# A change to a kernel

A Trainium2 kernel in Tile for eight cores. Each change is traced through the code before it is run; then its result is given, and at the end why.

## The inputs

From the reference program:

~~~python
D_MODEL = 1024
BATCH = 1
SEQ = 256
DEPTH = 2
HEAD_DIM = 64
N_GROUPS = 4
GROUP_WIDTH = D_MODEL // N_GROUPS
GROUP_HEADS = GROUP_WIDTH // HEAD_DIM
MIX_WIDTH = N_GROUPS * GROUP_WIDTH
IN_COLS = 9 * GROUP_WIDTH
MOBA_BLOCK = 256
MOBA_TOPK = 3
MOBA_QCHUNK = 16
DILATED_CFGS = ((128, 1), (512, 4), (2048, 16))
BAND = 128
CONV_WIDTH = 31
FFN_CONV_WIDTH = 3
D_FF = 2816
N_MEM = 256
ROPE_THETA = 10000.0
EPS = 1e-6
ATTN_SCALE = HEAD_DIM ** -0.5
kernel_name = 'hybrid_moba_dilated_conformer_block'
_drawn_inputs = setup_float32
def setup_float32(seed: int = 0) -> dict:
    key = jax.random.key(0)
    ks = jax.random.split(key, 24)
    f32 = jnp.float32
    def nrm(k, shape, scale):
        return jax.random.normal(k, shape, f32) * scale
    def gain(k, shape):
        return 1.0 + 0.02 * jax.random.normal(k, shape, f32)
    return {
        'x': nrm(ks[0], (BATCH, SEQ, D_MODEL), 1.0),
        'mem': nrm(ks[1], (BATCH, N_MEM, D_MODEL), 1.0),
        'norm_mix': gain(ks[2], (DEPTH, D_MODEL)),
        'w_in': nrm(ks[3], (DEPTH, D_MODEL, IN_COLS), D_MODEL ** -0.5),
        'q_norm_a': gain(ks[4], (DEPTH, HEAD_DIM)),
        'k_norm_a': gain(ks[5], (DEPTH, HEAD_DIM)),
        'q_norm_b': gain(ks[6], (DEPTH, HEAD_DIM)),
        'k_norm_b': gain(ks[7], (DEPTH, HEAD_DIM)),
        'q_norm_m': gain(ks[8], (DEPTH, HEAD_DIM)),
        'k_norm_m': gain(ks[9], (DEPTH, HEAD_DIM)),
        'mem_norm': gain(ks[10], (DEPTH, D_MODEL)),
        'w_mem_kv': nrm(ks[11], (DEPTH, D_MODEL, 2 * GROUP_WIDTH), D_MODEL ** -0.5),
        'conv_w': nrm(ks[12], (DEPTH, CONV_WIDTH, GROUP_WIDTH), CONV_WIDTH ** -0.5),
        'conv_b': nrm(ks[13], (DEPTH, GROUP_WIDTH), 0.02),
        'conv_ln_g': gain(ks[14], (DEPTH, GROUP_WIDTH)),
        'conv_ln_b': nrm(ks[15], (DEPTH, GROUP_WIDTH), 0.02),
        'w_conv_out': nrm(ks[16], (DEPTH, GROUP_WIDTH, GROUP_WIDTH), GROUP_WIDTH ** -0.5),
        'out_norm': gain(ks[17], (DEPTH, MIX_WIDTH)),
        'w_out': nrm(ks[18], (DEPTH, MIX_WIDTH, D_MODEL), MIX_WIDTH ** -0.5),
        'norm_ffn': gain(ks[19], (DEPTH, D_MODEL)),
        'w_up': nrm(ks[20], (DEPTH, D_MODEL, 2 * D_FF), D_MODEL ** -0.5),
        'ffn_conv_w': nrm(ks[21], (DEPTH, FFN_CONV_WIDTH, 2 * D_FF), FFN_CONV_WIDTH ** -0.5),
        'ffn_conv_b': nrm(ks[22], (DEPTH, 2 * D_FF), 0.02),
        'w_down': nrm(ks[23], (DEPTH, D_FF, D_MODEL), D_FF ** -0.5),
    }
def setup_float32(seed=0):
    import zlib
    import numpy as np
    out = dict(_drawn_inputs(seed))
    spreads = {}
    factors = {'q_norm_a': 7.508,
     'k_norm_a': 6.61,
     'q_norm_b': 7.186,
     'k_norm_b': 6.813,
     'q_norm_m': 5.41,
     'k_norm_m': 5.119,
     'mem_norm': 3.676,
     'conv_ln_g': 4.91,
     'conv_ln_b': 5.162,
     'out_norm': 2.747,
     'norm_ffn': 3.852,
     'ffn_conv_b': 3.697}
    for name, (base, spread) in spreads.items():
        noise = np.random.default_rng([zlib.crc32(name.encode()), seed]).standard_normal(out[name].shape)
        drawn = base * np.exp(spread * noise) if base else spread * noise
        out[name] = __import__('jax').numpy.asarray(drawn.astype(out[name].dtype))
    for name, factor in factors.items():
        out[name] = (out[name] * factor).astype(out[name].dtype)
    return out
def setup_inputs():
    return {k: jnp.asarray(v).astype(jnp.bfloat16) for k, v in setup_float32(0).items()}
~~~

## The kernel

This version passes the check below. Parts that the changes do not touch are left out, as marked.

~~~python
import numpy as np
import ml_dtypes
from concourse import mybir
import concourse.bass as bass
AF = mybir.ActivationFunctionType
ALU = mybir.AluOpType
AX = mybir.AxisListType
ET = mybir.EngineType
f32 = mybir.dt.float32
f16 = mybir.dt.float16
bf = mybir.dt.bfloat16
GROUPS = [list(range(8))]
EPS = 1e-6
# ... lines 14 to 20 left out
def _tables():
# ... lines 22 to 31 left out
    bias = []
# ... lines 33 to 41 left out
    return np.ascontiguousarray(cs), np.stack(bias), pick.astype(ml_dtypes.bfloat16)
def kernel(tc, ins, outs):
    nc = tc.nc
    V, S, P, T, D = nc.vector, nc.scalar, nc.gpsimd, nc.tensor, nc.sync
    cs_np, bias_np, pick_np = _tables()
    cs_d = nc.inline_tensor(cs_np, name="rope_cs")
# ... lines 48 to 53 stand in the diff
    def dma(out, in_, eng=None):
        i = (eng or D).dma_start(out=out, in_=in_)
        for g in gate[0] or ():
            tc.add_manual_dep(i.ins, g.ins.name, mybir.DependencyInfo(mybir.DependencyClass.Sync, mybir.DependencyReason.DATA), reason="order")
        return i
    pid = nc.partition_id()
    selfcol = pid * 64 + (pid // 4) * 512
    memcol = (pid % 4) * 64
    with tc.sbuf_pool(name="sb", bufs=1) as sb, tc.psum_pool(name="pp", bufs=1) as pp, \
            tc.manual_schedule(engines={ET.PE, ET.DVE, ET.Activation}):
        cnt = [0]
        def ps(bank, shape, dt=f32):
            cnt[0] += 1
            n = int(np.prod(shape[1:]))
            t = pp.tile([128, 512 if dt == f32 else 1024], dt, name=f"bank{bank}_{cnt[0]}", tag=f"bank{bank}")
            v = t[0 : shape[0], 0:n]
            if len(shape) == 3:
                v = v.rearrange("p (a b) -> p a b", a=shape[1])
            elif len(shape) == 4:
                v = v.rearrange("p (a b c) -> p a b c", a=shape[1], b=shape[2])
            return v
        def st(shape, dt, name):
            cnt[0] += 1
            return sb.tile(shape, dt, name=f"{name}_{cnt[0]}")
        def sc(shape, dt, name, bufs=1):
            cnt[0] += 1
            return sb.tile(shape, dt, name=f"{name}_{cnt[0]}", tag=name, bufs=bufs)
# ... lines 81 to 87 left out
        def bc_mid(ap, k):
            return ap.unsqueeze(1).to_broadcast([ap.shape[0], k, ap.shape[1]])
        def bc_in(ap, n):
            return ap.unsqueeze(2).to_broadcast([ap.shape[0], ap.shape[1], n])
        act = S.activation
        xm = st([64, 1024], bf, "xm")
        xs = st([128, 2, 1024], bf, "xs")
        idb = st([128, 128], bf, "idb")
        hcon = st([128, 3, 128], f16, "hcon")
        idh, cen0, cen1 = hcon[:, 0, :], hcon[:, 1, :], hcon[:, 2, :]
        cvm = st([16, 2, 128], bf, "cvm")
        cv = st([86, 2, 128], bf, "cv")
        gr = st([6, 2, 64], bf, "gr")
# ... lines 101 to 106 stand in the diff
        wcv = [st([128, 8, 512], bf, f"wcv{l}") for l in range(2)]
        wco = [st([128, 2, 256], bf, f"wco{l}") for l in range(2)]
        wo = [st([128, 8, 1024], bf, f"wo{l}") for l in range(2)]
        woc = [st([128, 2, 1024], bf, f"woc{l}") for l in range(2)]
        wup = [st([128, 8, 704], bf, f"wup{l}") for l in range(2)]
        wdn = [st([128, 3, 1024], bf, f"wdn{l}") for l in range(2)]
        def load_self(l, js=range(4)):
            for j in js:
                src = (selfcol, selfcol + 256, memcol + 2048, selfcol + 512)[j]
                dma(w4[l][:, :, 64 * j : 64 * j + 64],
                    ins["w_in"][l][:, bass.ds(src, 64)].rearrange("(k p) c -> p k c", p=128))
        def load_kv(l, js=range(2)):
            for j in js:
                dma(wkv[l][:, :, 64 * j : 64 * j + 64],
                    ins["w_mem_kv"][l][:, bass.ds(memcol + 256 * j, 64)].rearrange("(k p) c -> p k c", p=128))
# ... lines 122 to 128 left out
        def load_out_conv(l):
            dma(woc[l][:], ins["w_out"][l][512:768, :].rearrange("(k p) c -> p k c", p=128))
        def load_out(l, part):
            w = ins["w_out"][l]
            if part < 2:
                dma(wo[l][0:64, 4 * part : 4 * part + 4, :], w[256 * part : 256 * part + 256, :].rearrange("(k p) c -> p k c", p=64))
            else:
                dma(wo[l][64:128, 0:4, :], w[768:1024, :].rearrange("(k p) c -> p k c", p=64))
        def load_up(l, j):
            dma(wup[l][:, :, 352 * j : 352 * j + 352],
                ins["w_up"][l][:, bass.ds(pid * 352 + 2816 * j, 352)].rearrange("(k p) c -> p k c", p=128))
# ... lines 140 to 152 stand in the diff
            lambda: dma(pick[:], pick_d[bass.ds(pid // 4, 1)].rearrange("o a b c -> (o a) b c")),
            lambda: dma(csT[:], cs_d[:]),
            lambda: dma(hcon[:], idh_d[:].rearrange("p (a b) -> p a b", a=3)),
            lambda: dma(cv[18:20, :, :], ins["conv_b"].rearrange("l (r p) -> r l p", p=128)),
            lambda: dma(cv[24:86, :, :], ins["conv_w"].rearrange("l j (t p) -> (j t) l p", p=128)),
            lambda: dma(cv[20:22, :, :], ins["conv_ln_g"].rearrange("l (r p) -> r l p", p=128)),
            lambda: dma(cv[22:24, :, :], ins["conv_ln_b"].rearrange("l (r p) -> r l p", p=128)),
            lambda: dma(cv[16:18, :, :], on[:, 512:768].rearrange("l (r p) -> r l p", p=128)),
            lambda: dma(cv[0:8, :, :], ins["norm_ffn"].rearrange("l (r p) -> r l p", p=128)),
# ... lines 162 to 167 stand in the diff
            for f in small[:n]:
# ... lines 169 to 187 stand in the diff
        eps1, eps256 = eps[:, 0:1], eps[:, 1:2]
        ones = st([128, 128], bf, "ones")
        P.memset(ones[:], 2.0 ** -10)
        ones18 = st([128, 128], bf, "ones18")
        P.memset(ones18[:], 2.0 ** -18)
        onesf = st([128, 128], f32, "onesf")
        P.memset(onesf[:], 1.0)
        on256 = st([128, 128], bf, "on256")
        P.memset(on256[:], 2.0 ** -8)
        d1 = st([128, 128], bf, "d1")
        P.memset(d1[:], 0.0)
        P.memset(d1[0:64, 0:64], 2.0 ** -8)
        P.memset(d1[64:128, 64:128], 2.0 ** -8)
# ... lines 201 to 209 stand in the diff
        snd = st([128, 8, 32], f16, "snd")
        P.memset(snd[64:128, :, :], 0.0)
        def hview(key, i):
            t = hts[key][i]
            return t[:, :, 32:288] if key == "m" else t[:]
        def hk(key, k):
            return hview(key, k // 4)[:, k % 4, :]
        def warm(bank, n):
            p = ps(bank, [128, 4, 128])
            for _ in range(n):
                T.matmul(p, ones[:], bc_mid(ones[:], 4), start=True, stop=True)
# ... lines 221 to 226 stand in the diff
        gmix = st([128, 2, 8], f32, "gmix")
        V.tensor_scalar(gmix[:], gp0[:, :, 0:8], 1.0 / 16, None, ALU.mult)
        gmem = st([128, 2, 8], f32, "gmem")
        V.tensor_copy(gmem[:], gp0[:, :, 8:16])
        ssx = st([128, 2], f32, "ssx")
        junk = sc([128, 8, 4, 32], bf, "part0")
        junk = junk[:].rearrange("p a b c -> p (a b c)")
        xmT_p = ps(6, [128, 8, 64], bf)
        xps = [ps(h, [128, 4, 256], bf) for h in range(2)]
        mhT = st([128, 8, 256], f16, "mhT")
        xT = st([128, 8, 32], f32, "xT")
        idf = st([128, 128], f32, "idf")
        mh = [st([128, 8, 32], f16, f"mh{l}") for l in range(2)]
        def gather_mem(l):
            with tc.collective(replica_groups=GROUPS, shared_outs=[mhT[:]], sems=1) as cc:
                inc = cc.remote_dma_broadcast_einops(
# ... lines 243 to 286 stand in the diff
        cvT = st([128, 2, 86], f32, "cvT")
        fT = st([128, 2, 3, 8], f32, "fT")
        def start_tabs():
            G = ps(5, [128, 4, 2, 64])
            for j in range(4):
                T.matmul(G[:, j, :, :], pick[:, j, :], gr[:], start=True, stop=True)
            S.copy(Gs[:], G)
            def tabs(l, G):
                sw = bass.AP(G.tensor, G.offset + 64 * l + 32, [list(G.ap[0]), [128, 2], [-32, 2], [1, 32]])
                for t in range(2):
                    V.tensor_tensor(tabA[l][:, t, 0:2, :], G[:, 0:2, l, :], bc_mid(csT[:, t, 0, :], 2), ALU.mult)
# ... lines 298 to 303 left out
        def start_cv():
# ... lines 305 to 308 left out
            V.tensor_scalar(cvT[:, :, 0:8], p[:, :, 0:8], 1.0 / 16, None, ALU.mult)
        def start_fr():
            p2 = ps(7, [128, 2, 3, 8], bf)
            for l in range(2):
                for t in range(3):
                    w = min(128, 352 - 128 * t)
                    T.transpose(p2[0:w, l, t, :], fr[:, l, 128 * t : 128 * t + w], idb[0:8, 0:8])
            V.tensor_copy(fT[:, :, 0:2, :], p2[:, :, 0:2, :])
            V.tensor_copy(fT[0:96, :, 2, :], p2[0:96, :, 2, :])
        C_FFN, C_ON, C_ONC, C_CB, C_LG, C_LB, C_CW = 0, 8, 16, 18, 20, 22, 24
        kmT = [st([64, 256], f16, f"kmT{l}") for l in range(2)]
# ... lines 320 to 328 stand in the diff
                kv = o["kv"]
                kf = o["kf"] = sc([128, 2, 128], f16, "kf")
                S.copy(kf[:], kv)
                sq = sc([128, 2, 64], f32, "ksq")
                V.tensor_tensor(sq[:], kf[:, :, 0:64], kf[:, :, 0:64], ALU.mult)
                o["ss"] = sc([128, 2], f32, "kss")
                V.tensor_reduce(o["ss"][:], sq[:], AX.X, ALU.add)
                rstd(o["ss"][:], o["ss"][:], eps1, 1.0 / 64)
                vmm[l] = kf[:, :, 64:128]
            def norm():
                kn = sc([128, 2, 64], f16, "kn")
                for t in range(2):
                    V.scalar_tensor_tensor(kn[:, t, :], o["kf"][:, t, 0:64], o["ss"][:, t : t + 1], Gs[:, 3, l, :], ALU.mult, ALU.mult)
                kp = ps(b1, [64, 256], f16)
                for t in range(2):
                    T.transpose(kp[:, 128 * t : 128 * t + 128], kn[:, t, :], idh)
                S.copy(kmT[l][:], kp)
            return proj, stats, norm
        def mix(l, x, extra=()):
# ... lines 348 to 350 left out
            def a_proj0():
                o["pq"] = [ps(2 + t, [128, 256]) for t in range(2)]
                for k in range(4):
                    for t in range(2):
                        T.matmul(o["pq"][t], hk("m", k)[:, 128 * t : 128 * t + 128], w4[l][:, k, :], start=(k == 0), stop=False)
            def a_proj1():
                for t in range(2):
                    for k in range(4, 8):
                        T.matmul(o["pq"][t], hk("m", k)[:, 128 * t : 128 * t + 128], w4[l][:, k, :], start=False, stop=(k == 7))
            def a_ms():
                o["e"] = sc([128, 2], f32, "ae")
                if l == 0:
# ... lines 363 to 376 stand in the diff
                sq = o["sq", t] = sc([128, 3, 64], f32, f"asq{t}")
                act(sq[:], qf[:, 0:3, :], AF.Square)
            def a_rope(t):
                qf = o["qf", t]
                t1 = o["t1", t] = sc([128, 3, 64], f16, f"t1{t}")
                V.tensor_tensor(t1[:], qf[:, 0:3, :], tabA[l][:, t, :, :], ALU.mult)
                t2 = o["t2", t] = sc([128, 2, 64], f16, f"t2{t}")
                pa = qf[:, 0:2, :]
                swapped = bass.AP(pa.tensor, pa.offset + 32, [list(pa.ap[0]), [64, 2], [-32, 2], [1, 32]])
# ... lines 386 to 392 left out
            def a_qn(t):
                qn = o["qn", t] = sc([128, 3, 64], f16, f"qn{t}")
                V.tensor_tensor(qn[:], o["t1", t][:], bc_in(o["ss", t][:], 64), ALU.mult)
                o["tp", t] = ps(t, [64, 2, 128], f16)
                for j in range(2):
                    T.transpose(o["tp", t][:, j, :], qn[:, j, :], idh)
                if t == 0:
                    o["tm"] = ps(7, [64, 2, 128], f16)
                T.transpose(o["tm"][:, t, :], qn[:, 2, :], idh)
            def a_v():
# ... lines 403 to 405 left out
            def a_qkT(t):
                if t == 0:
                    o["qT"] = sc([64, 2, 128], f16, "qT")
                    o["kT"] = sc([64, 2, 128], f16, "kT")
                if t == 0:
                    S.copy(o["qT"][:, t, :], o["tp", t][:, 0, :])
                    S.copy(o["kT"][:, t, :], o["tp", t][:, 1, :])
                else:
                    V.tensor_copy(o["qT"][:, t, :], o["tp", t][:, 0, :])
                    V.tensor_copy(o["kT"][:, t, :], o["tp", t][:, 1, :])
# ... lines 416 to 430 stand in the diff
            RNG = ((0, 128), (128, 384), (384, 640))
            def a_max(i):
                a, b = RNG[i]
                lp = o["lp", i]
                if i < 2:
                    V.tensor_tensor_reduce(out=o["lg"][:, a:b], in0=lp, in1=bias[:, a:b], scale=-1.0, scalar=1e38,
                                           op0=ALU.add, op1=ALU.min, accum_out=o["nm"][:, i : i + 1])
                    e = act(o["pr"][:, a:b], o["lg"][:, a:b], AF.Exp, bias=o["nm"][:, i : i + 1], scale=-1.0, accum_out=o["sm"][:, i : i + 1])
                    gate[0] = [e]
                else:
                    V.tensor_reduce(o["nm"][:, 2:3], lp, AX.X, ALU.max, negate=True)
                    act(o["pr"][:, a:b], lp, AF.Exp, bias=o["nm"][:, 2:3], accum_out=o["sm"][:, 2:3])
# ... lines 443 to 445 left out
                V.tensor_scalar(o["pr"][:, a:b], o["pr"][:, a:b], o["ars"][:, i : i + 1], None, ALU.mult)
# ... lines 447 to 453 left out
                    V.tensor_copy(o["pT"][:, a:b, :], o["pt", i])
                else:
                    S.copy(o["pT"][:, a:b, :], o["pt", i])
            def a_pv(i):
                v, pT = o["v"], o["pT"]
# ... lines 459 to 470 left out
            def a_send():
                rcv = o["rcv"] = sc([128, 8, 32], f16, "rcv")
                with tc.collective(replica_groups=GROUPS, shared_outs=[rcv[:]], sems=1) as cc:
                    inc = cc.remote_dma_broadcast_einops(rcv[:], snd[:], remote_sem=cc.sems[0], rearrange="R p S f -> S p R f")
                    cc.wait_inc(cc.sems[0], inc, acquire=[rcv[:]])
            def c_win(i):
                if i == 0:
                    o["win"] = sc([128, 8, 64], f16, "win")
                V.tensor_copy(o["win"][:, 4 * i : 4 * i + 4, :], hts["m"][i][:, :, bass.ds(pid * 32, 64)])
            def c_proj(i):
                if i == 0:
                    o["cp"] = ps(4, [128, 4, 64])
                    o["cmm"] = bank_group()
                for k in range(4 * i, 4 * i + 4):
                    for c in range(4):
# ... lines 486 to 492 stand in the diff
            def c_val():
                v = o["cv"] = sc([128, 2, 64], f32, "cval")
                V.tensor_tensor(v[:], o["cp"][:, 0:2, :], bc_mid(o["rw"][:], 2), ALU.mult)
            def sigmoid(g):
# ... lines 497 to 504 stand in the diff
                V.tensor_tensor(u[:], o["cv"][:], o["g"][:], ALU.mult)
                o["prod"] = sc([128, 62, 32], f16, "prod")
            def c_prod(n):
                j0, j1, eng = TAPS[n]
                ua = o["u"][:]
                cw = cvT[:, l, C_CW : C_CW + 62]
                src = bass.AP(ua.tensor, ua.offset + 2 + j0, [list(ua.ap[0]), [1, j1 - j0], [64, 2], [1, 32]])
                eng.tensor_tensor(
                    o["prod"][:, 2 * j0 : 2 * j1, :].rearrange("p (j t) r -> p j t r", t=2),
                    src,
                    cw[:, 2 * j0 : 2 * j1].rearrange("p (j t) -> p j t", t=2).unsqueeze(3).to_broadcast([128, j1 - j0, 2, 32]),
                    ALU.mult,
                )
            CSUM = (0, 3, 1, 2, 4)
            def c_sum(n):
                if n == 0:
                    o["cz"] = ps(5, [128, 512])
                j0, j1, _ = TAPS[CSUM[n]]
                for j in range(j0, j1):
                    T.matmul(o["cz"][:, 0:64], idh, o["prod"][:, 2 * j : 2 * j + 2, :], start=(n == 0 and j == j0), stop=(n == 4 and j == j1 - 1))
# ... lines 525 to 527 left out
            def c_y():
# ... lines 529 to 542 left out
            def c_ln():
# ... lines 544 to 549 left out
            def c_out():
# ... lines 551 to 559 left out
            def c_mm():
# ... lines 561 to 570 left out
            def c_fin():
# ... lines 572 to 574 left out
            def p_sq():
# ... lines 576 to 589 left out
                rstd(o["rs"][:], gp, eps1)
            def p_mm():
                rs, og = o["rs"], o["og"]
                mx = sc([128, 8, 32], f16, "mx")
                V.tensor_tensor(mx[:, 0:4, :], og[:, 0:4, :], bc_mid(rs[:, 0, :], 4), ALU.mult)
                V.tensor_tensor(mx[0:64, 4:8, :], og[0:64, 4:8, :], bc_mid(rs[0:64, 1, :], 4), ALU.mult)
                o["wp"] = ps(3, [128, 8, 32])
                mm = bank_group()
                for r in range(8):
# ... lines 599 to 657 stand in the diff
        def all_gather(key, h, mo):
            ms = msm if key == "m" else msf
            dst = [hview(key, i).rearrange("p k (R f) -> p k R f", R=8) for i in range(2)]
            outs_ = [t[:] for t in hts[key]] + [ms[:]]
            with tc.collective(replica_groups=GROUPS, shared_outs=outs_, sems=3) as cc:
                inc = []
# ... lines 664 to 674 stand in the diff
            xn = sc([128, 8, 32], f32, "xn", 2)
            sq = sc([128, 8, 32], bf, "nsq")
            h = [sc([128, 4, 32], f16, "h", 4) for _ in range(2)]
# ... lines 678 to 701 stand in the diff
            def up(i, half):
                t, gv = divmod(i, 2)
                w = W[t]
                if half == 0:
                    ups[i] = ps(i % 2, [128, 256])
                c0 = 352 * gv + 128 * t
                for k in range(4 * half, 4 * half + 4):
                    T.matmul(ups[i][0:w, :], wup[l][:, k, c0 : c0 + w], hk("f", k), start=(k == 0), stop=(k == 7))
            def evac(i):
                w = W[i // 2]
                V.tensor_tensor(ub[i][0:w, 2:258], ups[i][0:w, :], msf[0:w, :], ALU.mult)
            def conv(i):
                t, gv = divmod(i, 2)
# ... lines 715 to 721 stand in the diff
                else:
                    hs[t] = sc([128, 256], bf, f"fh{t}")
                    V.scalar_tensor_tensor(hs[t][0:w, :], cps[i][0:w, :], fT[0:w, l, t, 7:8], hs["a", t][0:w, :], ALU.add, ALU.mult)
            S.preload_act_table_set(SILU)
# ... lines 726 to 752 left out
            for b in range(4):
# ... lines 754 to 756 left out
                src = acc[b].rearrange("p k (s r) -> p k s r", s=8)
# ... lines 758 to 761 left out
            with tc.collective(replica_groups=GROUPS, shared_outs=[t[:] for t in rcv], sems=2) as cc:
                inc = []
                for i in range(2):
                    inc.append(cc.remote_dma_broadcast_einops(rcv[i][:], part[i][:], remote_sem=cc.sems[i], rearrange="R p S k f -> S p R k f"))
                for i in range(2):
                    cc.wait_inc(cc.sems[i], inc[i], acquire=[rcv[i][:]])
            in_wait()
            return rcv
        def summed(rcv):
            out = []
            for i in range(2):
                p = ps(i, [128, 4, 32])
                for r in range(8):
                    T.matmul(p, idb[:], rcv[i][:, r, :, :], start=(r == 0), stop=(r == 7))
                out.append(p)
            return out
        def halves(wp):
# ... lines 779 to 805 stand in the diff
        load_self(1)
# ... lines 807 to 816 stand in the diff
        rcv = ffn(0, mem_in_wait)
        x = residual(x, summed(rcv), gmix[:, 1, :], "m")
        load_out_conv(1)
        load_out(1, 1)
        load_out(1, 2)
        load_up(1, 0)
        mn()
        wp, x = mix(1, x)
# ... lines 825 to 832 stand in the diff
                p = ps(2 + i, [128, 2, 128])
                for b in range(2):
                    for q in range(2):
                        c = 64 * i + 32 * q
# ... lines 837 to 839 left out
        full = [xs[64 * i : 64 * i + 64, :, :].rearrange("p a (b c) -> p (a b) c", c=256) for i in range(2)]
        xo = st([128, 2, 128], bf, "xo")
# ... lines 842 to 849 left out
        with tc.collective(replica_groups=GROUPS, shared_outs=full, sems=2) as cc:
            inc = []
            for i in range(2):
                inc.append(cc.remote_dma_broadcast_einops(full[i], xo[64 * i : 64 * i + 64, :, :].rearrange("p a b -> p (a b)"), remote_sem=cc.sems[i], repeat="R p f -> S p R f"))
            for i in range(2):
                cc.wait_inc(cc.sems[i], inc[i], acquire=[full[i]])
# ... lines 856 to 858 left out
~~~

## The check

Each version is built for the chip and then run in the instruction-level simulator with its race detector on. The run must end, and the outputs must be finite and agree with the reference within bounds. A version can fail by a data race, a semaphore race, a deadlock, NaN or inf, wrong values, a read of memory that it has not written, or a refusal by the build. The simulator fills memory that was never written with NaN and refuses most reads of bytes that still belong to an earlier tile. Tile gives a tile its slot at its first write; tiles of one tag take their slots in the order in which the code first writes them, while other ready work may be reordered; a deadlock over slots is found when the kernel is built. The race detector takes semaphore waits and drains, with what follows from them, as order. Queue order serves between TensorE's matmuls and transposes, except in the row-tile case below; on another engine it does not order a compute instruction's write after an earlier compute instruction's read, whatever the distance. It also counts as data races, when nothing orders them, two engines on one PSUM bank and 32-partition quadrant, reads included; two matmuls from different row tiles of one tiling mode into one bank and quadrant; and two Pool instructions in which different Q7 cores both read or both write the same 16 partitions, the cores being counted from each operand's start partition. A wait on an engine's compute instruction covers its earlier compute instructions. Most reads of SBUF or PSUM bytes last written under another tensor's name are refused, padding included.

## Change 1, to the kernel above

~~~diff
--- before.py
+++ after.py
@@ -48,6 +48,10 @@
     bias_d = nc.inline_tensor(bias_np, name="att_bias")
     pick_d = nc.inline_tensor(pick_np, name="gain_pick")
     id_np = np.concatenate([np.eye(128), -np.full((128, 128), 2.0 ** -8), np.eye(128) - 2.0 ** -8], 1)
+    mask_np = np.zeros((128, 40), np.float32)
+    for p in range(128):
+        mask_np[p, [p // 32, 4 + p // 32, 8 + p % 32]] = 1.0
+    mask_d = nc.inline_tensor(mask_np, name="row_masks")
     idb_d = nc.inline_tensor(np.eye(128).astype(ml_dtypes.bfloat16), name="ident_b")
     idh_d = nc.inline_tensor(id_np.astype(np.float16), name="ident_h")
     gate = [None]
@@ -101,6 +105,8 @@
         pick = st([6, 4, 128], bf, "pick")
         csT = st([128, 2, 2, 64], f32, "csT")
         bias = st([128, 384], f32, "bias")
+        masks = st([128, 40], f32, "masks")
+        own8, own32 = masks[:, 0:8], masks[:, 8:40]
         fr = st([8, 2, 352], bf, "fr")
         w4 = [st([128, 8, 256], bf, f"w4{l}") for l in range(2)]
         wkv = [st([128, 8, 128], bf, f"wkv{l}") for l in range(2)]
@@ -140,13 +146,12 @@
         def load_down(l):
             dma(wdn[l][:, 0:2, :], ins["w_down"][l][bass.ds(pid * 352, 256), :].rearrange("(k p) c -> p k c", p=128))
             dma(wdn[l][0:96, 2, :], ins["w_down"][l][bass.ds(pid * 352 + 256, 96), :])
+        dma(idb[:], idb_d[:], S)
         dma(cvm[0:8, :, :], ins["norm_mix"].rearrange("l (r p) -> r l p", p=128), S)
-        dma(idb[:], idb_d[:], S)
         dma(cvm[8:16, :, :], ins["mem_norm"].rearrange("l (r p) -> r l p", p=128), S)
-        dma(xm[32:64, :], ins["mem"][0])
         dma(xs[:, 0, :], ins["x"][0][0:128, :])
         dma(xs[:, 1, :], ins["x"][0][128:256, :])
-        dma(xm[0:32, :], ins["x"][0][bass.ds(pid * 32, 32), :])
+        dma(xm[32:64, :], ins["mem"][0])
         on = ins["out_norm"]
         small = [lambda j=j, nm=nm: dma(gr[j : j + 1, :, :], ins[nm].rearrange("(o l) d -> o l d", o=1)) for j, nm in enumerate(GAINS)]
         small += [
@@ -162,6 +167,7 @@
             lambda: dma(cv[8:16, :, 0:64], on[:, 0:512].rearrange("l (r p) -> r l p", p=64)),
             lambda: dma(cv[8:12, :, 64:128], on[:, 768:1024].rearrange("l (r p) -> r l p", p=64)),
             lambda: dma(cv[12:16, :, 64:128], on[:, 768:1024].rearrange("l (r p) -> r l p", p=64)),
+            lambda: dma(masks[:], mask_d[:]),
             lambda: dma(bias[:], bias_d[bass.ds(pid // 4, 1), :, :].rearrange("a p c -> (a p) c")),
         ]
         def some(n):
@@ -169,19 +175,23 @@
                 f()
             del small[:n]
         S.preload_act_table_set(LNEXP)
-        for j in range(4):
-            load_self(0, (j,))
-            some(2)
-        for j in range(2):
-            load_kv(0, (j,))
-            some(2)
+        load_self(0)
+        some(8)
+        dma(xm[0:32, :], ins["x"][0][bass.ds(pid * 32, 32), :])
+        load_kv(0)
+        some(1)
         load_conv(0, (0,))
-        some(4)
+        some(2)
         load_conv(0, (1,))
-        some(9)
+        some(10)
         load_conv(0, (2,))
         load_out_conv(0)
         load_out(0, 0)
+        for l in range(2):
+            for gv in range(2):
+                off = pid * 352 + 2816 * gv
+                dma(fr[3 * gv : 3 * gv + 3, l, :], ins["ffn_conv_w"][l][:, bass.ds(off, 352)])
+                dma(fr[6 + gv : 7 + gv, l, :], ins["ffn_conv_b"][l : l + 1, bass.ds(off, 352)])
         eps = st([128, 2], f32, "eps")
         P.memset(eps[:, 0:1], EPS)
         P.memset(eps[:, 1:2], EPS / 256)
@@ -201,9 +211,9 @@
         hts = {"m": [st([128, 4, 288], f16, f"htm{h}") for h in range(2)], "f": [st([128, 4, 256], f16, f"htf{h}") for h in range(2)]}
         for h in range(2):
             P.memset(hts["m"][h][:, :, 0:32], 0.0)
-        msm = st([128, 2, 288], f32, "msm")
+        msm = st([128, 9, 34], f32, "msm")
         msf = st([128, 256], f32, "msf")
-        P.memset(msm[:, :, 0:32], 1.0)
+        P.memset(msm[:, 0, :], 1.0)
         ub = [st([128, 258], f16, f"ub{i}") for i in range(6)]
         for i in range(6):
             P.memset(ub[i][:, 0:2], 0.0)
@@ -221,6 +231,7 @@
         def rstd(out, src, bias_ap, scale=1.0):
             act(out, src, AF.Ln, bias=bias_ap, scale=scale)
             act(out, out, AF.Exp, scale=-0.5)
+        warm(5, 5)
         gp0 = ps(7, [128, 2, 16], bf)
         for l in range(2):
             T.transpose(gp0[:, l, :], cvm[:, l, :], idb[0:16, 0:16])
@@ -243,44 +254,45 @@
                     mhT[:].rearrange("p k (R f) -> p k R f", R=8), mh[l][:], remote_sem=cc.sems[0], repeat="R p k f -> S p k R f")
                 cc.wait_inc(cc.sems[0], inc, acquire=[mhT[:]])
         for k in range(8):
+            T.transpose(xps[k // 4][:, k % 4, 0:128], xs[:, 0, 128 * k : 128 * k + 128], idb[:])
+        act(junk, xs[:, 0, :], AF.Square, accum_out=ssx[:, 0:1])
+        for k in range(8):
             T.transpose(xmT_p[:, k, 32:64], xm[32:64, 128 * k : 128 * k + 128], idb[32:64, 32:64])
         sq0 = st([128, 8, 32], bf, "sq0")
         act(sq0[:], xmT_p[:, :, 32:64], AF.Square)
+        for k in range(8):
+            T.transpose(xps[k // 4][:, k % 4, 128:256], xs[:, 1, 128 * k : 128 * k + 128], idb[:])
         mp0 = ps(7, [128, 32])
         for k in range(8):
             T.matmul(mp0, ones[:], sq0[:, k, :], start=(k == 0), stop=(k == 7))
-        for k in range(8):
-            T.transpose(xps[k // 4][:, k % 4, 0:128], xs[:, 0, 128 * k : 128 * k + 128], idb[:])
         rm = st([128, 32], f32, "rm")
         rstd(rm[:], mp0, eps1)
+        for k in range(4):
+            V.tensor_scalar(hk("m", k), xps[0][:, k, :], gmix[:, 0, k : k + 1], None, ALU.mult)
+            act(hk("m", k + 4), xps[1][:, k, :], AF.Copy, scale=gmix[:, 0, k + 4 : k + 5])
         mr = sc([128, 8, 32], f32, "rog")
         V.tensor_tensor(mr[:], xmT_p[:, :, 32:64], bc_mid(rm[:], 8), ALU.mult)
         V.tensor_tensor(mh[0][:], mr[:], bc_in(gmem[:, 0, :], 32), ALU.mult)
         gather_mem(0)
-        act(junk, xs[:, 0, :], AF.Square, accum_out=ssx[:, 0:1])
-        for k in range(8):
-            T.transpose(xps[k // 4][:, k % 4, 128:256], xs[:, 1, 128 * k : 128 * k + 128], idb[:])
-        for k in range(4):
-            V.tensor_scalar(hk("m", k), xps[0][:, k, :], gmix[:, 0, k : k + 1], None, ALU.mult)
-            act(hk("m", k + 4), xps[1][:, k, :], AF.Copy, scale=gmix[:, 0, k + 4 : k + 5])
         act(junk, xs[:, 1, :], AF.Square, accum_out=ssx[:, 1:2])
         mcol0 = st([128, 2, 2], f32, "mcol0")
         def start_own():
+            p = ps(4, [128, 8, 32], bf)
             for k in range(8):
-                T.transpose(xmT_p[:, k, 0:32], xm[0:32, 128 * k : 128 * k + 128], idb[0:32, 0:32])
-            V.tensor_copy(xT[:], xmT_p[:, :, 0:32])
+                T.transpose(p[:, k, :], xm[0:32, 128 * k : 128 * k + 128], idb[0:32, 0:32])
+            V.tensor_copy(xT[:], p)
             V.tensor_tensor(mh[1][:], mr[:], bc_in(gmem[:, 1, :], 32), ALU.mult)
         def start_ms():
             V.tensor_scalar(mcol0[:, 1, :], ssx[:], 2.0 ** -18, None, ALU.mult)
             rstd(mcol0[:, 0, :], mcol0[:, 1, :], eps256)
         def start_msb():
             V.tensor_copy(idf[:], idb[:])
-            p = ps(6, [128, 256])
+            p = ps(4, [128, 256])
             for t in range(2):
                 ids = st([128, 128], f32, f"ids{t}")
                 V.tensor_scalar(ids[:], idf[:], mcol0[:, 0, t : t + 1], None, ALU.mult)
                 T.matmul(p[:, 128 * t : 128 * t + 128], onesf[:], ids[:], start=True, stop=True)
-            V.tensor_copy(msm[:, 0, 32:288], p)
+            V.tensor_copy(msm[:, 1:9, 0:32], p.rearrange("p (a b) -> p a b", a=8))
         tabA = [st([128, 2, 3, 64], f16, f"tabA{l}") for l in range(2)]
         tabB = [st([128, 2, 2, 64], f16, f"tabB{l}") for l in range(2)]
         Gs = st([128, 4, 2, 64], f32, "Gs")
@@ -320,9 +332,11 @@
         vmm = [None, None]
         def mem_steps(l, b0, b1):
             o = {}
-            def proj():
-                kv = o["kv"] = ps(b0, [128, 2, 128])
-                for t in range(2):
+            def proj(ts=range(2)):
+                if 0 in ts:
+                    o["kv"] = ps(b0, [128, 2, 128])
+                kv = o["kv"]
+                for t in ts:
                     for k in range(8):
                         T.matmul(kv[:, t, :], mhT[:, k, 128 * t : 128 * t + 128], wkv[l][:, k, :], start=(k == 0), stop=(k == 7))
             def stats():
@@ -363,14 +377,12 @@
                     o["rv"] = mcol0[:, 0, :]
                     V.tensor_scalar(o["e"][:], mcol0[:, 1, :], EPS / 256, EPS, ALU.add, ALU.mult)
                 else:
-                    p = ps(7, [128, 2, 2])
-                    for a in range(2):
-                        for t in range(2):
-                            T.matmul(p[:, a, t : t + 1], msm[0:1, a, 32 + 128 * t : 160 + 128 * t], onesf[0:1, 0:1], start=True, stop=True)
-                    V.tensor_scalar(o["e"][:], p[:, 1, :], EPS / 256, EPS, ALU.add, ALU.mult)
-                    rv = sc([128, 2], f32, "arv")
-                    V.tensor_copy(rv[:], p[:, 0, :])
-                    o["rv"] = rv[:]
+                    mc = sc([128, 2, 8], f32, "amc")
+                    V.tensor_tensor(mc[:], msm[:, 1:9, 32:34].rearrange("p r a -> p a r"), bc_mid(own8, 2), ALU.mult)
+                    mv = sc([128, 2, 2], f32, "amv")
+                    V.tensor_reduce(mv[:], mc[:].rearrange("p a (t q) -> p a t q", t=2), AX.X, ALU.add)
+                    V.tensor_scalar(o["e"][:], mv[:, 1, :], EPS / 256, EPS, ALU.add, ALU.mult)
+                    o["rv"] = mv[:, 0, :]
             def a_ev(t):
                 qf = o["qf", t] = sc([128, 4, 64], f16, f"qf{t}")
                 S.copy(qf[:].rearrange("p a b -> p (a b)"), o["pq"][t])
@@ -416,15 +428,15 @@
                     o["qmT"] = sc([64, 1, 128], f16, "qmT")
                     S.copy(o["qmT"][:], o["tm"][:, bass.ds(pid // 4, 1), :])
             def a_s0():
+                for n, s in (("lg", [128, 384]), ("nm", [128, 3]), ("sm", [128, 3]), ("ars", [128, 3])):
+                    o[n] = sc(s, f32, n)
+                o["pr"] = sc([128, 640], f16, "pr")
+                o["pT"] = sc([128, 5, 128], f16, "pT")
                 o["lp", 0] = ps(2, [128, 128])
                 T.matmul(o["lp", 0], o["qT"][:, 0, :], o["kT"][:, 0, :], start=True, stop=True)
             def a_s1():
                 o["lp", 1] = ps(3, [128, 256])
                 T.matmul(o["lp", 1], o["qT"][:, 1, :], o["kT"][:].rearrange("p a b -> p (a b)"), start=True, stop=True)
-                for n, s in (("lg", [128, 384]), ("nm", [128, 3]), ("sm", [128, 3]), ("ars", [128, 3])):
-                    o[n] = sc(s, f32, n)
-                o["pr"] = sc([128, 640], f16, "pr")
-                o["pT"] = sc([128, 5, 128], f16, "pT")
             def a_s2():
                 o["lp", 2] = ps(6, [128, 256])
                 T.matmul(o["lp", 2], o["qmT"][:, 0, :], kmT[l][:], start=True, stop=True)
@@ -486,7 +498,7 @@
                         o["cmm"](o["cp"][:, c, :], wcv[l][:, k, 128 * c : 128 * c + 128], o["win"][:, k, :], stop=(k == 7))
             def c_gate():
                 rw = o["rw"] = sc([128, 64], f32, "rw")
-                V.tensor_copy(rw[:], msm[:, 0, bass.ds(pid * 32, 64)])
+                V.tensor_copy(rw[:].rearrange("p (a b) -> p a b", a=2), msm[:, bass.ds(pid, 2), 0:32])
                 g = o["g"] = sc([128, 2, 64], f32, "cg")
                 V.tensor_tensor(g[:], o["cp"][:, 2:4, :], bc_mid(rw[:], 2), ALU.mult)
                 V.tensor_scalar(g[:], g[:], CLAMP, None, ALU.max)
@@ -497,8 +509,14 @@
                 act(g, g, AF.Exp, scale=-1.0)
                 act(g, g, AF.Ln, bias=1.0)
                 act(g, g, AF.Exp, scale=-1.0)
-            def c_sig():
-                sigmoid(o["g"][:])
+            def c_sig(i):
+                g = o["g"][:]
+                if i == 0:
+                    act(g, g, AF.Exp, scale=-1.0)
+                elif i == 1:
+                    act(g, g, AF.Ln, bias=1.0)
+                else:
+                    act(g, g, AF.Exp, scale=-1.0)
             TAPS = ((0, 6, V), (6, 12, V), (12, 17, V), (17, 24, P), (24, 31, P))
             def c_u():
                 u = o["u"] = sc([128, 2, 64], f16, "cu")
@@ -599,59 +617,61 @@
                     n = 128 if r < 4 else 64
                     for d in range(8):
                         mm(o["wp"][:, d, :], wo[l][0:n, r, 128 * d : 128 * d + 128], mx[0:n, r, :], stop=(r == 7))
+            c = 5.0 if l == 0 else 0.0
             add(0.0, a_proj0)
             add(0.1, lambda: c_win(0))
             add(0.73, a_proj1)
             add(0.75, lambda: c_win(1))
             add(1.35, lambda: a_ev(0))
-            add(1.5, lambda: c_proj(0))
-            add(1.7, lambda: c_proj(1))
+            add(1.4, a_ms)
+            add(1.5 + c, lambda: c_proj(0))
+            add(1.7 + c, lambda: c_proj(1))
             add(1.8, lambda: a_ev(1))
             add(1.9, lambda: a_rope(0))
-            add(2.1, a_ms)
             add(2.2, lambda: a_red(0))
             add(2.4, lambda: a_rope(1))
+            add(2.5 + c, c_gate)
+            add(2.51 + c, lambda: c_sig(0))
             add(2.6, lambda: a_red(1))
-            add(2.7, c_gate)
-            add(2.75, c_sig)
-            add(2.8, lambda: a_qn(0))
-            add(2.9, c_val)
-            add(3.2, lambda: a_qkT(0))
-            add(3.3, a_s0)
-            add(3.4, lambda: a_qn(1))
-            add(3.5, a_v)
-            add(3.7, lambda: a_qkT(1))
-            add(3.8, c_u)
-            add(3.85, lambda: c_prod(3))
-            add(3.86, lambda: c_prod(4))
+            add(2.65 + c, lambda: c_sig(1))
+            add(2.7, lambda: a_qn(0))
+            add(2.72 + c, lambda: c_sig(2))
+            add(2.8 + c, c_val)
+            add(2.9, lambda: a_qkT(0))
+            add(3.0, a_s0)
+            add(3.1, lambda: a_qn(1))
+            add(3.2 + c, c_u)
+            add(3.21 + c, lambda: c_prod(3))
+            add(3.22 + c, lambda: c_prod(4))
+            add(3.25, lambda: a_qkT(1))
+            add(3.3, lambda: a_max(0))
+            add(3.35 + c, lambda: c_prod(0))
             add(3.9, a_s1)
             add(3.95, a_s2)
-            add(4.0, lambda: a_max(0))
-            add(4.1, lambda: c_prod(0))
-            add(4.4, lambda: a_max(1))
+            add(4.3, lambda: a_max(1))
+            add(4.5, a_v)
+            add(4.6 + c, lambda: c_prod(1))
             add(4.7, lambda: a_max(2))
             add(4.8, lambda: a_pn(0))
+            add(4.85 + c, lambda: c_prod(2))
             add(5.0, lambda: a_pT(0))
             add(5.05, lambda: a_pv(0))
-            add(5.1, lambda: c_sum(0))
             add(5.2, lambda: a_pn(1))
-            add(5.3, lambda: c_prod(1))
             add(5.4, lambda: a_pn(2))
+            for n in range(5):
+                add(5.45 + n / 100 + c, lambda n=n: c_sum(n))
             add(5.6, lambda: a_pT(1))
             add(5.7, lambda: a_pT(2))
             add(5.8, lambda: a_pv(2))
             add(5.9, lambda: a_pv(1))
             add(6.0, a_send)
-            add(6.05, lambda: c_prod(2))
-            for n in range(1, 5):
-                add(6.1 + n / 100, lambda n=n: c_sum(n))
-            add(6.5, c_y)
-            add(7.0, c_ln)
-            add(7.5, c_out)
-            add(8.0, c_mm)
-            add(8.2, p_sq)
-            add(8.5, c_fin)
-            add(9.2, p_mm)
+            add(6.5 + c, c_y)
+            add(7.0 + c, c_ln)
+            add(7.2 if l else 11.7, p_sq)
+            add(7.5 + c, c_out)
+            add(8.0 + c, c_mm)
+            add(8.3 if l else 12.6, p_mm)
+            add(8.5 + c, c_fin)
             for _, _, f in sorted(steps, key=lambda s: (s[0], s[1])):
                 f()
             return o["wp"], o["xc"][:]
@@ -664,11 +684,10 @@
                 for i in range(2):
                     inc.append(cc.remote_dma_broadcast_einops(dst[i], h[i][:], remote_sem=cc.sems[i], repeat="R p k f -> S p k R f"))
                 if key == "m":
-                    dm = msm[:, :, 32:288].rearrange("p a (R f) -> p a R f", R=8)
-                    inc.append(cc.remote_dma_broadcast_einops(dm, mo[:], remote_sem=cc.sems[2], repeat="R p a f -> S p a R f"))
+                    inc.append(cc.remote_dma_broadcast_einops(msm[:, 1:9, :], mo[:], remote_sem=cc.sems[2], repeat="R p f -> S p R f"))
                 else:
                     dm = msf[:].rearrange("p (R f) -> p R f", R=8)
-                    inc.append(cc.remote_dma_broadcast_einops(dm, mo[:, 0, :], remote_sem=cc.sems[2], repeat="R p f -> S p R f"))
+                    inc.append(cc.remote_dma_broadcast_einops(dm, mo[:, 0:32], remote_sem=cc.sems[2], repeat="R p f -> S p R f"))
                 for i in range(3):
                     cc.wait_inc(cc.sems[i], inc[i], acquire=[outs_[i]])
         def residual(x, delta, g, key):
@@ -678,24 +697,28 @@
             hs = [slice(0, 4), slice(4, 8)]
             for i in range(2):
                 V.tensor_tensor(xn[:, hs[i], :], x[:, hs[i], :], delta[i], ALU.add)
-            gate[0] = [V.tensor_tensor(h[i][:], xn[:, hs[i], :], bc_in(g[:, hs[i]], 32), ALU.mult) for i in range(2)]
+            for i in range(2):
+                V.tensor_tensor(h[i][:], xn[:, hs[i], :], bc_in(g[:, hs[i]], 32), ALU.mult)
             act(sq[:], xn[:], AF.Square)
             warm(5, 2)
             p = ps(6, [128, 32])
             for k in range(8):
                 T.matmul(p, ones18[:], sq[:, k, :], start=(k == 0), stop=(k == 7))
-            mo = sc([128, 2, 32], f32, "mo", 2)
-            rstd(mo[:, 0, :], p, eps256)
+            mo = sc([128, 34], f32, "mo", 2)
+            act(mo[:, 0:32], p, AF.Ln, bias=eps256)
+            gate[0] = [act(mo[:, 0:32], mo[:, 0:32], AF.Exp, scale=-0.5)]
             if key == "m":
-                V.tensor_copy(mo[:, 1, :], p)
+                jk = sc([128, 2, 32], f32, "jk")
+                for a, src in ((1, p), (0, mo[:, 0:32])):
+                    gate[0].append(V.tensor_tensor_reduce(out=jk[:, a, :], in0=src, in1=own32, scale=1.0, scalar=0.0,
+                                                          op0=ALU.mult, op1=ALU.add, accum_out=mo[:, 32 + a : 33 + a]))
             all_gather(key, h, mo)
             warm(5, 5)
             return xn[:]
-        dg = st([128, 18, 128], bf, "dg")
         def prep_diag(l, t):
             w = min(128, 352 - 128 * t)
             src = fT[0:w, l, t, 0:6].unsqueeze(2).to_broadcast([w, 6, w])
-            V.tensor_tensor(dg[0:w, 6 * t : 6 * t + 6, 0:w], bc_mid(idb[0:w, 0:w], 6), src, ALU.mult)
+            P.tensor_tensor(dg[l][0:w, 6 * t : 6 * t + 6, 0:w], bc_mid(idb[0:w, 0:w], 6), src, ALU.mult)
         def ffn(l, in_wait):
             W = [min(128, 352 - 128 * t) for t in range(3)]
             ups, cps, hs = {}, {}, {}
@@ -715,7 +738,7 @@
                 w = W[t]
                 cps[i] = ps(2 + i % 2, [128, 256])
                 for j in range(3):
-                    T.matmul(cps[i][0:w, :], dg[0:w, 6 * t + 3 * gv + j, 0:w], ub[i][0:w, j : j + 256], start=(j == 0), stop=(j == 2))
+                    T.matmul(cps[i][0:w, :], dg[l][0:w, 6 * t + 3 * gv + j, 0:w], ub[i][0:w, j : j + 256], start=(j == 0), stop=(j == 2))
                 if gv == 0:
                     hs["a", t] = sc([128, 256], f16, f"fa{t}")
                     act(hs["a", t][0:w, :], cps[i][0:w, :], AF.Silu, bias=fT[0:w, l, t, 6:7])
@@ -779,27 +802,30 @@
             return [wp[:, 0:4, :], wp[:, 4:8, :]]
         more_tabs = []
         mp, mt, mn = mem_steps(0, 6, 7)
+        dg = [None, None]
+        def diag(l):
+            dg[l] = st([128, 18, 128], bf, f"dg{l}")
+            for t in range(3):
+                prep_diag(l, t)
         extra = [
             (0.5, 0, lambda: more_tabs.append(start_tabs())),
-            (0.8, 1, start_ms),
-            (2.0, 2, start_msb),
-            (1.85, 3, start_own),
-            (2.65, 4, start_cv),
-            (3.55, 5, mp),
-            (3.6, 6, mt),
-            (3.94, 7, mn),
-            (6.9, 8, lambda: more_tabs[0](1)),
-            (4.1, 9, lambda: load_out(0, 1)),
-            (6.01, 10, lambda: load_out(0, 2)),
-            (6.02, 11, lambda: load_up(0, 0)),
-            (6.03, 12, lambda: load_up(0, 1)),
+            (1.2, 1, start_ms),
+            (2.65, 5, lambda: mp((0,))),
+            (3.3, 6, lambda: mp((1,))),
+            (3.35, 7, mt),
+            (3.94, 8, mn),
+            (5.0, 2, start_msb),
+            (5.1, 3, start_own),
+            (5.2, 4, start_cv),
+            (6.01, 9, lambda: load_out(0, 1)),
+            (6.02, 10, lambda: load_out(0, 2)),
+            (6.03, 11, lambda: load_up(0, 0)),
+            (6.04, 12, lambda: load_up(0, 1)),
+            (8.0, 13, lambda: more_tabs[0](1)),
+            (8.25, 14, start_fr),
+            (8.3, 15, lambda: diag(0)),
         ]
         wp, x = mix(0, xT[:], extra)
-        for l in range(2):
-            for gv in range(2):
-                off = pid * 352 + 2816 * gv
-                dma(fr[3 * gv : 3 * gv + 3, l, :], ins["ffn_conv_w"][l][:, bass.ds(off, 352)])
-                dma(fr[6 + gv : 7 + gv, l, :], ins["ffn_conv_b"][l : l + 1, bass.ds(off, 352)])
         x = residual(x, halves(wp), cvT[:, 0, C_FFN : C_FFN + 8], "f")
         load_down(0)
         gather_mem(1)
@@ -807,10 +833,8 @@
         load_kv(1)
         load_conv(1)
         load_out(1, 0)
-        start_fr()
-        for t in range(3):
-            prep_diag(0, t)
-        mp, mt, mn = mem_steps(1, 2, 3)
+        diag(1)
+        mp, mt, mn = mem_steps(1, 2, 6)
         def mem_in_wait():
             mp()
             mt()
@@ -825,8 +849,6 @@
         load_up(1, 1)
         x = residual(x, halves(wp), cvT[:, 1, C_FFN : C_FFN + 8], "f")
         load_down(1)
-        for t in range(3):
-            prep_diag(1, t)
         xr = st([128, 2, 128], f32, "xr")
         def turn_x():
             for i in range(2):
~~~

### Trace

1. Hunks in order.
- `mask_np` [128,40] goes to DRAM, and tile `masks` gives views `own8` and `own32`.
- Start DMAs are reordered. `some(n)` counts change. The `fr` loads move ahead of `mix(0)`.
- `msm` becomes [128,9,34], with row 0 set to 1.0. `warm(5,5)` is added.
- Start transposes are reordered. `start_own` and `start_msb` use bank 4.
- `proj` takes `ts`. `a_ms` in layer 1 uses masks in place of a bank 7 matmul.
- Score tiles are declared in `a_s0`. `c_gate` reads two rows of `msm`. `c_sig` is split in three.
- The step table is retimed, with `c`=5 in layer 0.
- `all_gather` sends 34 columns. `residual` builds `mo` [128,34] and `jk` and changes `gate`.
- `dg` becomes two tiles written by Pool. The `extra` table changes. `mem_steps(1, 2, 6)` replaces banks 2, 3.

2. Are all small loads still issued? `gr` has 6 rows, so there are 6 gain loads. The list holds 9 entries down to `norm_ffn`, three `cv` pieces, masks and bias: 14, so 20 in all. The calls drain 8+1+2+10=21. Masks is entry 19 and bias entry 20, so both are loaded.

3. Masks by hand. Partition 0 sets columns 0, 4, 8; partition 37 sets 1, 5, 13; partition 127 sets 3, 7, 39. So `own8` marks p//32 in each half, and `own32` marks p%32. The DMA fills all 40 columns of `masks` under its own name.

4. Does the new statistic give the value for each token? In `residual`, `ones18` sums over partitions, so every partition of `p` holds the same 32 values. `tensor_tensor_reduce` with mult, add and start 0.0 leaves src[p, p%32] in `mo[:, 33:34]` (from `p`) and `mo[:, 32:33]` (from rstd). In `a_ms`, `mc[p,a,r]` keeps r = p//32 and 4+p//32, and the reduction over q gives `mv[p,a,t]` = row 4t+p//32, column 32+a. For p=37, t=1 that is rank 5, column 5: token 165 = 128+37. For p=127, t=1 it is rank 7, column 31: token 255. `mv[:, 1, :]` is the mean square and `mv[:, 0, :]` the rstd, matching `o["e"]` and `o["rv"]`.

5. Operand legality there. The first reduce has one input in PSUM (`p`, bank 6) and one in SBUF; the PSUM page of the Trainium skill permits one PSUM tensor input. ACT's Ln and Vector both read bank 6, two engines on one bank, which Tile's per-bank tracking orders. The second reduce reads `mo[:, 0:32]` after the Exp, a tracked dependency. All 34 columns are written before the "m" send. The "f" send takes only `mo[:, 0:32]`, so its unwritten columns are never read.

6. `msm` layout. Row 0 is ones and row r+1 is rank r. The send writes `msm[:, 1:9, :]`, shape [128,8,34], as "S p R f". `c_gate` with pid 0 reads rows 0 and 1; with pid 3, rows 3 and 4; with pid 7, rows 7 and 8, all in bounds. The old slice pid*32..pid*32+64 named the same tokens. In layer 0, `start_msb` writes columns 0:32 of rows 1 to 8 at 5.0 and `c_gate` reads at 7.5. Columns 32:34 are read only in layer 1, after the acquire of `msm`.

7. Start block. Transposes from `xs` fill banks 0 and 1 completely before Vector reads bank 0 and ACT bank 1. `xmT_p` now has only row tile 32 writing bank 6. The own-row transposes, row tile 0, go to bank 4, so those two row tiles no longer share a bank. In bank 4 `start_msb` is drained by a Vector copy before `start_own`, and `start_own` is copied before `c_proj(0)` at 6.5. `ones` is set before `warm(5,5)`.

8. Layer 0 producers against readers. `start_ms` 1.2 precedes `a_ms` 1.4. `start_cv` 5.2 precedes `c_prod(3)` at 8.21. `start_own` 5.1 precedes every later use of x through `c_fin` at 13.5, and reads `mr` before `p_sq` at 11.7. `load_out` at 6.01 and 6.02 precedes `p_mm` at 12.6. `start_fr` 8.25 precedes `diag(0)` 8.3, and its `fr` rows 0 to 7 were loaded at the start.

9. Attention and convolution order, layer 1. `a_qkT(0)` 2.9, `a_s0` 3.0 and `a_max(0)` 3.3 have `lg`, `nm`, `sm`, `pr` declared in `a_s0`. `a_v` 4.5 precedes `a_pv(0)` 5.05. `c_gate` 2.5, Exp 2.51, Ln 2.65, Exp 2.72, `c_val` 2.8, `c_u` 3.2 keep their order. Products come at 3.21, 3.22, 3.35, 4.6, 4.85, and sums 5.45 to 5.49 follow all five. `start` falls only on n=0, `stop` on n=4. Layer 0 shifts every convolution step by 5, which keeps the order.

10. Banks. `kv` in bank 6 is written at 2.65 and 3.3, copied at 3.35, and `a_s2` takes bank 6 at 3.95. Half 0 is complete before half 1's start clears the has_written bits; the data stays. `tm` in bank 7 is read at 3.25, and `kp` takes bank 7 at 3.94. In layer 1 `kp` uses bank 6 after `residual`'s `p` has been read and before `a_s2`.

11. Could the moved steps close a slot cycle? Bank 4 now receives tiles at 5.0 and 5.1, around `a_pv(0)`, and bank 3 is held by `wp` from 12.6 across `c_mm` at 13.0. The banks of `a_pT`, `a_pv`, `start_cv`, `p_sq` and `c_mm` stand in omitted lines. The printed lines show no cycle, so this stays as residual risk.

12. `dg` on Pool. Inputs `idb` and `fT` and the output lie in SBUF and all start at partition 0, so each core keeps its own 16 partitions. For t=2, w=96: slots 12 to 17, partitions and columns 0:96, are exactly what `conv` reads. Separate tiles remove the reuse between layers. The GPSIMD page says successive Pool instructions are no barrier, but none reads another core's output here, and Tile orders the Vector writes of `fT` first. The second `dg` adds 4608 bytes; the weights total about 105 KiB, far below the limit.

13. `gate` now holds the Exp and, for "m", the two reduces; all precede the DMAs that wait on them, so no backward edge arises. `diag(1)` writes `dg1`, which layer 1 reads.

14. Weighing. The riskiest new access is `a_ms` reading `msm[:, 1:9, 32:34]`; it closes by the full 34-column send and the acquire of `msm`. No certain fault was found. The remaining doubt is a slot cycle in unprinted bank choices. The forecast is a pass.

Verdict before the run: it passes the check (chance of passing: 70 in 100).

### Result

The version passed the check.

## Why change 1 passed

A near version deadlocked:

~~~text
concourse.bass_interp.DeadlockException: Deadlock detected!
Tile bank6_91_374 (needed by I-375, InstMatmult from kernel.py::340) is waiting for a slot of tag 'bank6' of pool 'pp' (bufs=1); all of that tag's slots are held by bank6_54_237.
If the tiles on a line above must be live at the same time, raise bufs= for their tag or give some of them another tag.
Core 0, ins I-376, InstMatmult from kernel.py::340 deadlocked waiting for instruction I-375, InstMatmult from kernel.py::340 to start in instruction I-376
Core 0, ins I-377, InstMatmult from kernel.py::340 deadlocked waiting for instruction I-376, InstMatmult from kernel.py::340 to start in instruction I-377
[cut]
~~~

From that version to this one:

~~~diff
--- before.py
+++ after.py
@@ -278,7 +278,8 @@
         mcol0 = st([128, 2, 2], f32, "mcol0")
         def start_own():
+            p = ps(4, [128, 8, 32], bf)
             for k in range(8):
-                T.transpose(xmT_p[:, k, 0:32], xm[0:32, 128 * k : 128 * k + 128], idb[0:32, 0:32])
-            V.tensor_copy(xT[:], xmT_p[:, :, 0:32])
+                T.transpose(p[:, k, :], xm[0:32, 128 * k : 128 * k + 128], idb[0:32, 0:32])
+            V.tensor_copy(xT[:], p)
             V.tensor_tensor(mh[1][:], mr[:], bc_in(gmem[:, 1, :], 32), ALU.mult)
         def start_ms():
@@ -287,5 +288,5 @@
         def start_msb():
             V.tensor_copy(idf[:], idb[:])
-            p = ps(6, [128, 256])
+            p = ps(4, [128, 256])
             for t in range(2):
                 ids = st([128, 128], f32, f"ids{t}")
~~~

The weakest place is bank 6. The pool is `bufs=1`, so tag bank6 has one slot, and a tile keeps it until its last accessor has run. `xmT_p = ps(6, ...)` takes it first. The change then moves the memory projection to 2.65 (`mp((0,))`, whose `kv` is `ps(b0, ...)` with b0 = 6) and moves `start_own` to 5.1.

In the passing version the printed uses of `xmT_p` end with the Square into `sq0` and the multiply into `mr`, both issued before `mix(0, ...)`. The slot is therefore free at 2.65. `p = ps(4, [128, 8, 32], bf)` in `start_own` secures this.

The near version still had `start_own` transpose into `xmT_p[:, k, 0:32]` and copy from it. The PE is under `tc.manual_schedule`, so its order is the written one: the `kv` matmuls come first, the `start_own` transposes later. The first `kv` matmul (I-375) waits for the slot, and the slot waits for transposes queued behind it. The message names bank6_91_374 waiting and bank6_54_237 holding. The holder is `xmT_p`: `cnt` rises by one at each `ps`, `st` and `sc` call, and counting the printed calls from `xm` as 1 gives `xmT_p` the number 54 in its name. It is also the only earlier bank-6 tile printed.

In the kernel before the change `start_own` stood at 1.85 and `mp` at 3.55, so the order itself protected the shared tile. The rule comes from the code and the message. A deadlock over slots is found when the kernel is built, so the near version was never run.

On a chip. No chip run of this version is shown, and a pass in the simulator leaves that open.

The trace in hindsight. The forecast was right, but the trace did not close the slot risk that the near version exposes. Step 10 lists the bank 6 users from `kv` on and leaves out when `xmT_p` gives up the slot. Step 7 comes nearest: it notes that `start_own` left bank 6, but credits only the row tiles ("those two row tiles no longer share a bank").

One sentence of step 9 is false: "Layer 0 shifts every convolution step by 5" does not hold for `c_win(0)` and `c_win(1)`, which stay at 0.1 and 0.75 in both layers. They still come before `c_proj`, so the order that the step defends is kept. Step 4 is loose on scale: with `ones18` at 2^-18, `mv[:, 1, :]` is the mean square divided by 256, as `mcol0[:, 1, :]` is in layer 0, so the match it draws still holds.

Step 11 rests on left-out lines (`a_pT`, `a_pv`, `p_sq`, `c_mm`). Its doubt about a slot cycle is settled by the build. Step 8 rests partly on the left-out bodies of `p_sq` and `c_fin`. The run settles the masks and `msm` indexing only as far as the check's bounds reach.

To carry over. When steps on a manually ordered engine are retimed, list for each single-slot PSUM tag the last use of every earlier tile, and check that it still comes before the next tile's first write in that engine's order.
